# Two-layer modulated trunk with Fourier mixing and latent attention

A Trainium2 kernel in Tile, and a series of changes to it. Each change is traced through the code, then its result is given.

The kernel runs `DEPTH` = 2 layers over 512 rows of width 2048, with modulation vectors computed from `c` and `w_ada` by a background generator that is resumed between the steps of matmul groups. TensorE multiplies operands split into a high and a low float32r part (`split`, `mm3`) and accumulates in `psa` and `psm`, four one-bank slots each. A `Stream` of units loads raw weights into `wrp` and converts them into `bp` a few units ahead of use. VectorE and ScalarE evacuate the banks, apply gates, softmax and layer norm, and DRAM tiles carry `gated`, `szd` and `xs` between stages. Tile derives all semaphores from the order in which reads and writes are traced, and slots of each tag are taken in the order of first writes.

## The inputs

The reference program's inputs, by name, type and shape:

~~~text
x: float32 [1, 512, 2048]
c: float32 [1, 2048]
positions: int32 [1, 512]
w_ada: float32 [2, 2048, 6144]
b_ada: float32 [2, 6144]
w_in: float32 [2, 2048, 3904]
q_norm: float32 [2, 512]
w_q_b: float32 [2, 512, 1536]
kv_norm: float32 [2, 256]
w_kv_b: float32 [2, 256, 2048]
w_fmix: float32 [2, 8, 128, 128]
w_out: float32 [2, 2048, 2048]
ln_g: float32 [2, 2048]
ln_b: float32 [2, 2048]
~~~

## The kernel

This version passes the check below. Parts that the changes do not touch are left out, as marked.

~~~python
import math
from contextlib import ExitStack
import concourse.bass as bass
import concourse.tile as tile
from concourse import mybir
from concourse.masks import make_identity
from concourse._compat import with_exitstack
F32 = mybir.dt.float32
F32R = mybir.dt.float32r
I32 = mybir.dt.int32
AF = mybir.ActivationFunctionType
ALU = mybir.AluOpType
AX = mybir.AxisListType
PSUM = bass.MemoryType.PSUM
DRAM = bass.MemoryType.DRAM
P = 128
S = 512
D = 2048
NT = S // P
NK = D // P
H = 8
G = 8
DEPTH = 2
DIN = 3904
U0, Z0, CQ0, CKV0, ZA0 = 0, 1024, 2048, 2560, 2880
EPS = 1e-6
ALPHA = (2 * DEPTH) ** 0.25
SCALE = 1.0 / math.sqrt(192)
TWO_PI = 2.0 * math.pi
# ... lines 30 to 32 left out
MAGIC = 12582912.0
class Unit:
    def __init__(self, load, conv):
        self.load_fn, self.conv_fn = load, conv
        self.raw = self.out = None
    def load(self):
        if self.raw is None:
            self.raw = self.load_fn()
    def conv(self):
        if self.out is None:
            self.load()
            self.out = self.conv_fn(self.raw)
class Stream:
    def __init__(self, ahead_raw, ahead):
        self.units, self.ar, self.ac, self.pos = [], ahead_raw, ahead, 0
        self.limit = None
    def ahead(self, raw, conv):
        self.ar, self.ac = raw, conv
    def add(self, u):
        self.units.append(u)
    def next(self):
        self.start(1)
        self.pos += 1
        return self.units[self.pos - 1].out
    def start(self, extra=0):
        i, n = self.pos, len(self.units) if self.limit is None else self.limit
        for j in range(i, min(n, i + extra + self.ac)):
            self.units[j].conv()
        for j in range(i, min(n, i + extra + self.ar)):
            self.units[j].load()
@with_exitstack
def trunk_kernel(ctx: ExitStack, tc: tile.TileContext, x, c, positions, w_ada, b_ada, w_in, q_norm,
                 w_q_b, kv_norm, w_kv_b, w_fmix, w_out, ln_g, ln_b, dft, chan, invf, odds, out):
    nc = tc.nc
    SZ = [1, 2, 3, 4, 6]
    LEADS = [0.5, 0.6, 0.7, 0.5, 0.5]
    ZP, ZL, AP, CP, G0, G1 = 0.5, 1.0, 1.0, 1.4, 0.8, 1.6
    DL0, DLY = 2, 3
    HP = 250
    KO = 2
    NE, HA = 5, 2
    ROWS, LR = [0, 2, 1, 3], 600
    FW, UAH = 2, 6
    XE, RN0, PL, WL = 8, 2, 1, 2
    V, A, GP, PE, SP = nc.vector, nc.scalar, nc.gpsimd, nc.tensor, nc.sync
    const = ctx.enter_context(tc.tile_pool(name="const", bufs=1))
    wrp = ctx.enter_context(tc.tile_pool(name="wrp", bufs=3))
    acp = ctx.enter_context(tc.tile_pool(name="acp", bufs=2))
    bp = ctx.enter_context(tc.tile_pool(name="bp", bufs=35))
    adp = ctx.enter_context(tc.tile_pool(name="adp", bufs=6))
    t2p = ctx.enter_context(tc.tile_pool(name="t2p", bufs=9))
    smp = ctx.enter_context(tc.tile_pool(name="smp", bufs=4))
    psa = ctx.enter_context(tc.tile_pool(name="psa", bufs=4, space=PSUM))
    psm = ctx.enter_context(tc.tile_pool(name="psm", bufs=4, space=PSUM))
    drp = ctx.enter_context(tc.tile_pool(name="drp", bufs=1, space=DRAM))
    uid = [0]
    def nm(s):
        uid[0] += 1
        return f"{s}{uid[0]}"
    def big(shape, dt=F32R):
        return bp.tile(shape, dt, tag="b", name=nm("b"))
    def wraw(shape):
        return wrp.tile(shape, F32, tag="wr", name=nm("wr"))
    def t2(shape, dt=F32):
        return t2p.tile(shape, dt, tag="t2", name=nm("t2"))
    def sm(n, tag):
        return smp.tile([P, n], F32, tag=tag, name=nm(tag), bufs=4 if tag in ('mx', 'ssum') else 2)
    def pa():
        return psa.tile([P, 512], F32, tag="pa", name=nm("pa"))
    def pm():
        return psm.tile([P, 512], F32, tag="pm", name=nm("pm"))
    def f(ap):
        return ap.bitcast(F32)
    def split(hi, lo, src):
        A.copy(hi, src)
        V.tensor_tensor(lo, src, f(hi), op=ALU.subtract)
    def mm3(o, lh, ll, rh, rl, first, last):
        PE.matmul(o, lh, rh, start=first, stop=False)
        PE.matmul(o, lh, rl, start=False, stop=False)
        PE.matmul(o, ll, rh, start=False, stop=last)
    ct = const.tile([P, NK], F32, name="ct")
    vec = t2([108, P])
    posi = const.tile([P, NT], I32, name="posi")
    invt = const.tile([P, 32], F32, name="invt")
# ... lines 117 to 123 left out
    for tb in range(NT):
        t = [big([P, 1024], F32) for _ in range(2)]
        for j in range(2):
            SP.dma_start(t[j], x[0, tb * P:(tb + 1) * P, j * 1024:(j + 1) * 1024])
            if small:
                SP.dma_start(*small.pop(0))
        xt.append(t)
    ident = const.tile([P, P], F32, name="ident")
    make_identity(nc, ident)
    odd = const.tile([1, 258], F32R, name="odd")
    GP.dma_start(odd, odds)
    identr = const.tile([P, P], F32R, name="identr")
    V.tensor_copy(identr, ident)
    onec = const.tile([P, 1], F32, name="onec")
    V.memset(onec, 1.0)
    mhalf = const.tile([P, 4], F32, name="mhalf")
    V.memset(mhalf, -0.5)
    cact = const.tile([P, NK], F32, name="cact")
    A.activation(cact, ct, AF.Silu)
    def rsqrt_eps(dst, src, n, tag, mul=1.0):
        t = sm(n, tag + "_v")
        V.tensor_scalar(t, src, mul, EPS, op0=ALU.mult, op1=ALU.add)
        GP.tensor_tensor(dst, t, mhalf[:, :n], op=ALU.pow)
    pv = pm()
    PE.transpose(out=pv[:, :108], in_=vec, identity=ident[:108, :108])
    vecT = const.tile([P, 108], F32, name="vecT")
    V.tensor_copy(vecT, pv[:, :108])
    for l in range(DEPTH):
        V.tensor_scalar(vecT[:, 48 * l + 16:48 * l + 32], vecT[:, 48 * l + 16:48 * l + 32], 1.0, None, op0=ALU.add)
    xs = drp.tile([S, D], F32, name="xs")
    szd = drp.tile([2 * H, P, S], F32, name="szd")
    gated = drp.tile([DEPTH, D], F32, name="gated")
    modT = [const.tile([P, 48], F32, name=f"modT{l}") for l in range(DEPTH)]
    def ada_load(l, r, nr, pieces):
        w, o = sum(n for _, n in pieces), 0
        if l == 0 and pieces[0][0] < SZ[0] * P:
            t = big([P, nr, w], F32)
        else:
            t = adp.tile([P, nr, w], F32, tag="ada", name=nm("ada"))
        for c0, n in pieces:
            (GP if l == 1 and c0 >= 32 * P else SP).dma_start(t[:, :, o:o + n],
                         w_ada[l].rearrange("(p r) c -> p r c", p=P)[:, r:r + nr, c0:c0 + n])
            o += n
        return t
    def ada_finish(l, red, c0, n, parts):
        m, b = (t.rearrange("p (a k) -> p a k", k=16)[:, c0 // 16:c0 // 16 + parts, c0 % 16:c0 % 16 + n]
                for t in (modT[l], vecT[:, 48 * l:48 * l + 48]))
        V.tensor_tensor(m, red.rearrange("p (a k) -> p a k", a=parts), b, op=ALU.add)
    def ada_tiles(l, pieces):
        nr = 1024 // sum(n for _, n in pieces)
        t = []
        for r0 in range(0, NK, nr):
            if r0 == 12:
                st.units[0].load()
            t.append(ada_load(l, r0, nr, pieces))
        return t
    late = []
    def ada(l, pieces, cols, tiles=None):
        w = sum(n for _, n in pieces)
        nr = 1024 // w
        two = 2 if w <= 512 else 1
        acc = acp.tile([P, 1024], F32, tag="acc", name=nm("acc"))[:, :two * w].rearrange("p (a n) -> p a n", a=two)
        for r0 in range(0, NK, nr):
            t = tiles[r0 // nr] if tiles else ada_load(l, r0, nr, pieces)
            for r in range(r0, r0 + nr):
                a = acc[:, r % two]
                if r < two:
                    V.tensor_scalar(a, t[:, r - r0], cact[:, r:r + 1], None, op0=ALU.mult)
                else:
                    V.scalar_tensor_tensor(out=a, in0=t[:, r - r0], scalar=cact[:, r:r + 1], in1=a,
                                           op0=ALU.mult, op1=ALU.add)
            if r0 + nr < NK:
                yield
        def finish():
            ps = pm()
            for j in range(w // P):
                for a in range(two):
                    PE.matmul(ps[:, j:j + 1], acc[:, a, j * P:(j + 1) * P], onec, start=a == 0, stop=a == two - 1)
            ada_finish(l, ps[:, :w // P], *cols)
            if cols[0] == 40:
                ps = pm()
                PE.transpose(out=ps[0:16, 0:P], in_=modT[l][:, 32:48], identity=ident)
                row = t2([16, P])
                A.copy(row, ps[0:16, 0:P])
                SP.dma_start(gated[l:l + 1, :].rearrange("l (j q) -> (l j) q", q=P), row)
        late.append([DL0 if l == 0 and pieces[0][0] == SZ[0] * P else DLY, finish])
        yield
    def finish_late(steps=None):
        for e in list(late):
            if steps is not None:
                e[0] -= steps
            if steps is None or e[0] <= 0:
                late.remove(e)
                e[1]()
    def pairs(k0, nk):
        return [(k, min(2, k0 + nk - k)) for k in range(k0, k0 + nk, 2)]
    STEPS = [(sum(SZ[:i]), n) for i, n in enumerate(SZ)]
    def first_blocks(k, nk):
        return ([(k * P, nk * P), (D + k * P, nk * P)],
                (k, nk, 2))
    def chunks(nk):
        return [min(4, nk - i) for i in range(0, nk, 4)]
    def background():
# ... lines 227 to 245 left out
    def ln_stats(stats, tag):
        mv = sm(2, tag + "_mv")
        V.bn_aggr(mv, stats)
        rstd = sm(1, tag + "_rstd")
        rsqrt_eps(rstd, mv[:, 1:2], 1, tag)
        return mv, rstd
    def bns():
        return smp.tile([P, 4, 6], F32, tag="bns", name=nm("bns"))
    def normalise(t, sums=None):
        nmr, nmean = sm(1, 'nmr'), sm(1, 'nmean')
        if sums is not None:
            acc, rstd = sm(2, 'lnacc'), sm(1, 'ln_rstd')
            def junk():
                return adp.tile([P, 1024], F32, tag="ada", name=nm("junk"))
            V.tensor_scalar(nmean, sums[:, 0:1], sums[:, 1:2], -1.0 / D, op0=ALU.add, op1=ALU.mult)
            for j in range(2):
                A.activation(junk(), t[j], AF.Square, bias=nmean, accum_out=acc[:, j:j + 1])
            var = sm(1, 'var')
            V.tensor_scalar(var, acc[:, 0:1], acc[:, 1:2], None, op0=ALU.add)
            rsqrt_eps(rstd, var, 1, 'ln', 1.0 / D)
        else:
            stats = bns()
            for j in range(4):
                V.bn_stats(stats[:, j], t[j // 2][:, (j % 2) * 512:(j % 2) * 512 + 512])
            mv, rstd = ln_stats(stats, 'ln')
            V.tensor_scalar(nmean, mv[:, 0:1], -1.0, None, op0=ALU.mult)
        V.tensor_tensor(nmr, nmean, rstd, op=ALU.mult)
        for j in range(2):
            A.activation(t[j], t[j], AF.Identity, scale=rstd, bias=nmr)
    def transposed(xh, k):
        ps = pm()
        for tb in range(NT):
            PE.transpose(out=ps[:, tb * P:(tb + 1) * P],
                         in_=xh[tb][k // 8][:, (k % 8) * P:(k % 8) * P + P], identity=ident)
        return ps
    def make_h(l, src, k):
        t = t2([P, S])
        A.activation(t, src, AF.Identity, scale=modT[l][:, 16 + k:17 + k], bias=modT[l][:, k:k + 1])
        hk = big([P, 2, S])
        split(hk[:, 0], hk[:, 1], t)
        return hk
    for tb in range(NT):
        normalise(xt[tb])
    def dense(src, row0, col0, n, nr=2):
        def load():
            t = wraw([P, nr, n]) if nr > 1 else t2([P, nr, n])
            SP.dma_start(t, src[row0:row0 + nr * P, col0:col0 + n].rearrange("(r p) c -> p r c", p=P))
            return t
        def conv(t):
            h, l = big([P, nr, n]), big([P, nr, n])
            split(h, l, t)
            return h, l
        return Unit(load, conv)
    orow = const.tile([P, NK], F32, name="orow")
    xacc = [None]
    def fold_unit(src, k):
        def load():
            t = wraw([P, 1024])
            SP.dma_start(t, src[k * P:(k + 1) * P, U0:U0 + 1024])
            return t
        def conv(t):
            w, hi, lo = big([P, 1024], F32), big([P, 1024]), big([P, 1024])
            c = t.rearrange("p (g c) -> p g c", c=P)
            e = w[:, 0:512].rearrange("p (g c) -> p g c", c=64)
            V.tensor_tensor(e[:, :, 1:64], c[:, :, 1:64], c[:, :, 127:64:-1], op=ALU.add)
            V.tensor_tensor(w[:, 520:1024].rearrange("p (g c) -> p g c", c=63), c[:, :, 1:64], c[:, :, 127:64:-1],
                            op=ALU.subtract)
            A.copy(e[:, :, 0], c[:, :, 0])
            A.copy(w[:, 512:520], c[:, :, 64])
            split(hi, lo, w)
            r = orow[:, k:k + 1]
            if k == 0:
                xacc[0] = acp.tile([P, 1024], F32, tag="acc", name=nm("xacc"))
                V.tensor_scalar(xacc[0][:, :520], w[:, :520], r, None, op0=ALU.mult)
            else:
                V.scalar_tensor_tensor(out=xacc[0][:, :520], in0=w[:, :520], scalar=r, in1=xacc[0][:, :520],
                                       op0=ALU.mult, op1=ALU.add)
            return hi, lo
        return Unit(load, conv)
    def gcol(l, i):
        return vecT[:, 96 + 4 * l + i:97 + 4 * l + i]
    def kcol(l, i):
        return vecT[:, 104 + 2 * l + i:105 + 2 * l + i]
    def scaled(hi, lo, src, g):
        A.activation(hi, src, AF.Copy, scale=g)
        V.scalar_tensor_tensor(out=lo, in0=src, scalar=g, in1=f(hi), op0=ALU.mult, op1=ALU.subtract)
    def wq_unit(l, h0, nh, off, n):
        def load():
            t = wraw([P, 4, nh, n])
            for k in range(4):
                SP.dma_start(t[:, k], w_q_b[l, k * P:(k + 1) * P, :].rearrange(
                    "p (h c) -> p h c", c=192)[:, h0:h0 + nh, off:off + n])
            return t.rearrange("p k h c -> p k (h c)")
        def conv(t):
            s = [big([P, 2, 2, nh * n]) for _ in range(2)]
            for k in range(4):
                scaled(s[k // 2][:, 0, k % 2], s[k // 2][:, 1, k % 2], t[:, k], gcol(l, k))
            return lambda a, k: s[k // 2][:, a, k % 2]
        return Unit(load, conv)
    def wkv_unit(l, h0):
        def load():
            t = wraw([P, 2, 512])
            SP.dma_start(t, w_kv_b[l, :, h0 * 256:h0 * 256 + 512].rearrange("(k p) c -> p k c", p=P))
            return t
        def conv(t):
            s = [big([P, 2, 512]) for _ in range(2)]
            for k in range(2):
                scaled(s[k][:, 0], s[k][:, 1], t[:, k], kcol(l, k))
            return lambda a, k: s[k][:, a].rearrange("p (h s c) -> p h s c", h=2, s=2)
# ... lines 355 to 357 left out
    CQ, CKV, UA, UB = (CQ0, 512), (CKV0, 320), (U0, 512), (U0 + 512, 512)
    ZF = [(Z0, 512), (Z0 + 512, 512)]
    ZA = [(ZA0, 512), (ZA0 + 512, 512)]
    FIRST = [UA, UB, CQ, CKV] + ZF + ZA
    LAST = [UA, CQ, CKV, UB] + ZF + ZA
    def add_groups(src, groups):
        for c0, n in groups:
            for k2 in range(8):
                st.add(dense(src, k2 * 256, c0, n))
    for l in range(DEPTH):
# ... lines 368 to 387 left out
        ends.append(len(st.units))
    def tm_half(banks, w, act, k0, n, first, last, tbs=range(NT)):
        wh, wl = w
        nr = wh.shape[1]
        for tb in tbs:
            ts = slice(tb * P, (tb + 1) * P)
            for i in range(nr):
                a = act[k0 + i]
                mm3(banks[tb][:, :n], a[:, 0, ts], a[:, 1, ts], wh[:, i], wl[:, i],
                    first and i == 0, last and i == nr - 1)
    def fm_half(banks, w, act, k0, first, last):
        wh, wl = w
        nr = wh.shape[1]
# ... lines 401 to 406 left out
    def fourier_weights(l):
        cw, dt = [[None, None], [None, None]], []
        cc = big([P, 2, P], F32)
        GP.dma_start(cc, chan.rearrange("a p c -> p a c"))
        wf = big([P, G, P], F32)
        SP.dma_start(wf, w_fmix[l].rearrange("g m d -> m g d"))
        for hf in range(2):
            for a in range(2):
                ps = pm()
                PE.matmul(ps, cc[:, a], wf[:, hf * 4:hf * 4 + 4].rearrange("p g d -> p (g d)"),
                          start=True, stop=True)
                t = big([P, 2, 512])
                split(t[:, 0], t[:, 1], ps)
                cw[a][hf] = t
        for k in range(2):
            t = big([P, 2, S])
            for a in range(2):
                GP.dma_start(t[:, a], dft[a, k * P:(k + 1) * P, :])
            dt.append(t)
        return cw, dt
    def folded_constants(l):
        def keep(shape, dt=F32R):
            n[0] += 1
            if n[0] <= 6:
                return adp.tile(shape, dt, tag="ada", name=nm("fc"))
            return big(shape, dt)
        n = [0]
        cw, nq, dt = [[None, None], [None, None]], [], []
        cc = big([P, 2, P], F32)
        GP.dma_start(cc, chan.rearrange("a p c -> p a c"))
        wf = big([P, G, P], F32)
        SP.dma_start(wf, w_fmix[l].rearrange("g m d -> m g d"))
        for hf in range(2):
            for a in range(3):
                lhs = big([P, P], F32)
                if a < 2:
                    for d in range(2):
                        V.tensor_copy(lhs[:, d * 64:d * 64 + 64], cc[:, a, 0:64])
                else:
                    V.tensor_copy(lhs, cc[:, 0, 64:65].broadcast_to([P, P]))
                ps = pm()
                PE.matmul(ps, lhs, wf[:, hf * 4:hf * 4 + 4].rearrange("p g d -> p (g d)"), start=True, stop=True)
                t = keep([P, 2, 512])
                if a < 2:
                    GP.memset(f(t), 0.0)
                    for d in range(2):
                        rs = slice(d * 64, d * 64 + 64)
                        o, i = (x.rearrange("p (g e c) -> p g e c", e=2, c=P)[:, :, d] for x in (t[rs, 0], ps[rs]))
                        A.copy(o, i)
                        V.tensor_tensor(t[rs, 1].rearrange("p (g e c) -> p g e c", e=2, c=P)[:, :, d], i, f(o),
                                        op=ALU.subtract)
                    cw[a][hf] = t
                else:
                    for g in range(4):
                        cs, m = slice(g * P, g * P + P), ident[:, 120 + hf * 4 + g:121 + hf * 4 + g]
                        scaled(t[:, 0, cs], t[:, 1, cs], ps[:, cs], m)
                    nq.append(t)
        for k in range(2):
            t = keep([P, 2, S])
            for a in range(2):
                GP.dma_start(t[:, a], dft[a, k * P:(k + 1) * P, :])
            dt.append(t)
        return cw, nq, dt
    def rotary_tables():
        posf = const.tile([P, NT], F32, name="posf")
        V.tensor_copy(posf, posi)
        sin_t = const.tile([P, NT, 32], F32, name="sin_t")
        cos_t = const.tile([P, NT, 32], F32, name="cos_t")
# ... lines 475 to 489 left out
    def make_xT(k0, k1):
        for k in range(k0, k1, 2):
            if k0 == 0:
                t = adp.tile([P, 2, S], F32, tag="ada", name=nm("xT"))
            else:
                t = big([P, 2, S], F32)
            for i in range(2):
                A.copy(t[:, i], transposed(xt, k + i))
            xT.append(t)
# ... lines 499 to 503 left out
    make_xT(2, XE)
    for _ in ada(0, pieces0, cols0, tiles0):
        pass
    st.units[1].conv()
    finish_late()
    h = [None] * NK
    for k in range(SZ[0]):
        h[k] = make_h(0, xT[k // 2][:, k % 2], k)
    st.start()
    make_xT(XE, NK)
    def pair_h(p, k):
        ps = pm()
        t, v = t2([P, 2, 2, P]), t2([P, 2, 2, P])
        for i in range(2):
            for x in range(2):
                o = (i * 2 + x) * P
                PE.transpose(out=ps[:, o:o + P], in_=xh[p + 2 * x][k // 8][:, ((k + i) % 8) * P:][:, :P],
                             identity=ident)
        for i in range(2):
            m = k + i
            A.activation(t[:, i].rearrange("p x t -> p (x t)"), ps[:, i * 256:i * 256 + 256], AF.Identity,
                         scale=modT[1][:, 16 + m:17 + m], bias=modT[1][:, m:m + 1])
        V.tensor_tensor(v[:, :, 0], t[:, :, 0], t[:, :, 1], op=ALU.add)
        V.tensor_tensor(v[:, :, 1], t[:, :, 0], t[:, :, 1], op=ALU.subtract)
        if p == 0:
            A.copy(orow[:, k:k + 2], v[:, :, 1, 0])
        for i in range(2):
            m = k + i
            if p == 0:
                h[m] = big([P, 2, S])
            hi, lo = (h[m][:, a].rearrange("p (x b t) -> p x b t", x=2, b=2)[:, :, p] for a in range(2))
            split(hi, lo, v[:, i])
        hold[0] = nc.cur_bb.bb.instructions[-1]
    cw = dt = xh = None
    hold = [None]
    early = []
    for l in range(DEPTH):
        sums = {}
        def tm_group(g, work=lambda: None, ada=0):
            banks = [pa() for _ in range(NT)]
            for k2 in range(8):
                tm_half(banks, st.next(), h, k2 * 2, g[1], k2 == 0, k2 == 7)
                bg_step(ada)
                if k2 < 7:
                    work()
            return banks
        def first_group():
            banks = [pa() for _ in range(4)]
            def part(w, k0, p, last):
                wh, wl = w
                for j in range(4):
                    js = slice(j * P, (j + 1) * P)
                    o = banks[j].rearrange("p (x b t) -> p x b t", x=2, b=2)[:, :, p]
                    for i in range(2):
                        ah, al = (h[k0 + i][:, a].rearrange("p (x b t) -> p x b t", x=2, b=2)[:, :, p]
                                  for a in range(2))
                        mm3(o, wh[:, i, js], wl[:, i, js], ah, al, p == 0 and k0 + i == 0, last and i == 1)
            for k2 in range(NE):
                part(early[k2], k2 * 2, 0, False)
            for k2 in range(NE, 8):
                pair_h(0, k2 * 2)
            for k2 in range(8):
                pair_h(1, k2 * 2)
                if k2 < NE:
                    part(early[k2], k2 * 2, 1, False)
            for k2 in range(NE, 8):
                fm_half(banks, st.next(), h, k2 * 2, False, k2 == 7)
            return banks
        def fm_group(work=lambda: None, ada=0):
            banks = [pa() for _ in range(4)]
            for k2 in range(8):
                fm_half(banks, st.next(), h, k2 * 2, k2 == 0, k2 == 7)
                bg_step(ada)
                if k2 < 7:
                    work()
            return banks
# ... lines 580 to 609 left out
        def folded(src):
            u = [None] * 4
            for k in range(2):
# ... lines 613 to 616 left out
                for i, v in ((k, e), (k + 2, o)):
                    u[i] = big([P, 2, 512])
                    split(u[i][:, 0], u[i][:, 1], v)
            return u
        def u_pass():
            e, o, b = [pa(), pa()], [pa(), pa()], [pm(), pm()]
            for k in range(NK):
                wh, wl = st.next()
                for p in range(2):
                    es, os_ = slice(p * P, p * P + P), slice(256 + p * P, 256 + p * P + P)
                    for bank, ts, cs in ((e[p], es, slice(256, 520)), (b[p], es, slice(0, 256)),
                                         (o[p], os_, slice(520, 1024))):
                        mm3(bank[:, :cs.stop - cs.start], h[k][:, 0, ts], h[k][:, 1, ts], wh[:, cs], wl[:, cs],
                            k == 0, k == NK - 1)
            un = big([P, 2, 2, 2, P])
            GP.memset(f(un), 0.0)
            ue, uo = [], []
            for p in range(2):
                t = big([P, 2, 512])
                split(t[:, 0, 256:512], t[:, 1, 256:512], e[p][:, 0:256])
                split(un[:, 0, p, 0, 120:128], un[:, 0, p, 1, 120:128], e[p][:, 256:264])
                ue.append(t)
            for p in range(2):
                t = big([P, 2, 8, 64])
                split(t[:, 0, :, 1:64], t[:, 1, :, 1:64], o[p][:, :504].rearrange("p (g c) -> p g c", c=63))
                for a in range(2):
                    V.memset(f(t[:, a, :, 0]), 0.0)
                uo.append(t.rearrange("p a g c -> p a (g c)"))
            for p in range(2):
                split(ue[p][:, 0, 0:256], ue[p][:, 1, 0:256], b[p][:, 0:256])
            onesr = t2([P, P], F32R)
            V.memset(f(onesr), 1.0)
            xa = big([P, 1024])
            xl = big([P, 1024])
            split(xa[:, :520], xl[:, :520], xacc[0][:, :520])
            xr = big([1, 2, 512])
            for c0, c1 in ((0, 256), (256, 520)):
                ps = pm()
                PE.matmul(ps[:, :c1 - c0], onesr, xa[:, c0:c1], start=True, stop=False)
                PE.matmul(ps[:, :c1 - c0], onesr, xl[:, c0:c1], start=False, stop=True)
                split(xr[0:1, 0, c0:c0 + 256], xr[0:1, 1, c0:c0 + 256], ps[0:1, 0:256])
                if c1 == 520:
                    split(un[0:1, 1, 0, 0, 120:128], un[0:1, 1, 0, 1, 120:128], ps[0:1, 256:264])
            return ue, uo, un, xr
        def fourier_folded(u):
            ue, uo, un, xr = u
            def cosines(dst, kk, rr, n):
                ps = pm()
                for k in range(2):
                    mm3(ps[:, 0:258], kk[k][0], kk[k][1], dt[k][:, 0, 0:258], dt[k][:, 1, 0:258], k == 0, False)
                for a in range(2):
                    PE.matmul(ps[:, 0:258], rr[a], odd, start=False, stop=a == 1)
                split(dst[:, 0, 0:n], dst[:, 1, 0:n], ps[:, 0:n])
            an = big([P, 2, S])
            cosines(an, [(un[:, 0, k, 0], un[:, 0, k, 1]) for k in range(2)], [un[0:1, 1, 0, a] for a in range(2)], 258)
            yield
            for b in range(4):
                bs = slice(b * P, b * P + P)
                at = big([P, 2, S])
                cosines(at, [(ue[k][:, 0, bs], ue[k][:, 1, bs]) for k in range(2)], [xr[0:1, a, bs] for a in range(2)], 257)
                ps = pm()
                for k in range(2):
                    mm3(ps[:, 0:256], uo[k][:, 0, bs], uo[k][:, 1, bs], dt[k][:, 0, 256:512], dt[k][:, 1, 256:512],
                        k == 0, k == 1)
                split(at[:, 0, 257:512], at[:, 1, 257:512], ps[:, 1:256])
                yield
                yf.append(big([P, 2, S], F32))
                for i in range(2):
                    g = 2 * b + i
                    y = yf[-1][:, i]
                    gs = slice((g % 4) * P, (g % 4) * P + P)
                    c, s_, n = cw[0][g // 4], cw[1][g // 4], nq[g // 4]
                    pp, pq = pm(), pm()
                    mm3(pp[:, 0:258], c[:, 0, gs], c[:, 1, gs], at[:, 0, 0:258], at[:, 1, 0:258], True, False)
                    mm3(pp[:, 0:258], n[:, 0, gs], n[:, 1, gs], an[:, 0, 0:258], an[:, 1, 0:258], False, True)
                    mm3(pq[:, 0:256], s_[:, 0, gs], s_[:, 1, gs], at[:, 0, 256:512], at[:, 1, 256:512], True, True)
                    ev = t2([P, 258])
                    A.copy(ev, pp[:, 0:258])
                    V.tensor_tensor(y[:, 1:256], ev[:, 1:256], pq[:, 1:256], op=ALU.subtract)
                    V.tensor_tensor(y[:, 257:512], ev[:, 1:256], pq[:, 1:256], op=ALU.add)
                    V.tensor_copy(y[:, 0:257:256], ev[:, 0:257:256])
                    yield
        def gates():
            for j in range(8):
# ... lines 701 to 704 left out
                yield
        def unfolded(banks, dst):
            for j in range(4):
                t, z = t2([P, S]), t2([P, S])
                A.copy(t, banks[j])
                V.tensor_tensor(z[:, 0:256], t[:, 0:256], t[:, 256:512], op=ALU.add)
                V.tensor_tensor(z[:, 256:512], t[:, 0:256], t[:, 256:512], op=ALU.subtract)
                A.activation(z, z, AF.Silu, scale=0.5)
                SP.dma_start(szd[dst + j], z)
        def runner(gen, n=1):
            def run():
                for _ in range(n):
                    next(gen, None)
            return run
        def drain(gen):
            for _ in gen:
                pass
        def gate_f(zg, zs):
            for j in range(4):
                y = yf[zg * 2 + j // 2][:, j % 2]
                V.tensor_tensor(y, y, zs[j], op=ALU.mult)
        def silu(banks, dst=None):
            zs = [t2([P, S]) if dst is None else dst[j] for j in range(4)]
            for j in range(4):
                A.activation(zs[j], banks[j], AF.Silu)
            return zs
# ... lines 731 to 787 left out
        def latent_q(src):
            p = latent(src, 512, 512)
            yield
            cq.extend(to_feat(p, k) for k in range(4))
# ... lines 792 to 871 left out
        def scores(hd, qh):
            es = []
            for q2 in range(2):
# ... lines 875 to 877 left out
                mm3(ps, q[:, 0, qs_], q[:, 1, qs_], k[:, 0], k[:, 1], True, False)
                PE.matmul(ps, qrs[hd][:, qs_], krs[0][:, 0], start=False, stop=False)
                PE.matmul(ps, qrs[hd][:, qs_], krs[0][:, 1], start=False, stop=True)
                mx = sm(1, 'mx')
                V.reduce_max(mx, ps, axis=AX.X, negate=True)
                e = t2([P, S])
                ssum = sm(1, 'ssum')
                A.activation(e, ps, AF.Exp, bias=mx, accum_out=ssum)
                V.reciprocal(ssum, ssum)
                A.activation(e, e, AF.Copy, scale=ssum)
                es.append(e)
            return es
        def probs_T(es):
            pts = []
            for kp in range(2):
                ps = pm()
                for k_ in range(2):
                    kb = kp * 2 + k_
                    for q2 in range(2):
                        o = k_ * 256 + q2 * P
                        PE.transpose(out=ps[:, o:o + P], in_=es[q2][:, kb * P:(kb + 1) * P], identity=ident)
                t = big([P, 2, 2, 256])
                split(t[:, 0], t[:, 1], ps.rearrange("p (k c) -> p k c", k=2))
                pts.append(t)
            return pts
        pys = {}
        def weighted(hd, qh, pts):
# ... lines 905 to 913 left out
            if qh == 1:
                yg = t2([P, S])
                V.tensor_tensor(yg, py, sz, op=ALU.mult)
                t = big([P, 2, S])
                split(t[:, 0], t[:, 1], yg)
                y.append(t)
        def spill(zg, zs):
            for j in range(4):
                SP.dma_start(szd[zg * 4 + j], zs[j])
        if l == 0:
            for step, (k0, nk) in enumerate(STEPS):
                final = k0 + nk == NK
                if step > 0:
                    finish_late()
                with tc.high_priority(offset=HP):
                    for k in range(k0, k0 + nk) if step else ():
                        h[k] = make_h(0, xT[k // 2][:, k % 2], k)
                if final:
                    cw, dt = fourier_weights(0)
                left = [0 if final else float(sum(NK // (1024 // (256 * n)) for n in chunks(STEPS[step + 1][1])))]
                pace = left[0] / (8.0 * len(pairs(k0, nk)) * LEADS[step])
                def k_group(g, banks, work=lambda: None):
                    n = g[1]
                    k00, k01 = (0, NK) if g == UA else (k0, k0 + nk)
                    for k, nr in pairs(k0, nk):
                        w = st.next()
                        p_ = min(pace, left[0])
                        left[0] -= p_
                        bg_step(p_ if p_ > 0 else ZL if final else ZP)
                        if g in ZF or g in ZA:
                            fm_half(banks, w, h, k, k == k00, k + nr == k01)
                        else:
                            tm_half(banks, w, h, k, n, k == k00, k + nr == k01)
                        work()
                    if g == UA:
                        return banks
                    if k0 == 0:
                        sums[g] = [big([P, 2, n], F32) for _ in range(2)]
                    s_ = [sums[g][tb // 2][:, tb % 2] for tb in range(NT)]
                    for tb in range(NT):
                        if k0 == 0:
                            if tb % 2 and (g in ZF or g in ZA):
                                V.tensor_copy(s_[tb], banks[tb][:, :n])
                            else:
                                A.copy(s_[tb], banks[tb][:, :n])
                        else:
                            V.tensor_tensor(s_[tb], s_[tb], banks[tb][:, :n], op=ALU.add)
                    return s_
                if step == 0:
                    keep = [pa() for _ in range(NT)]
                if not final:
                    for i, g in enumerate(FIRST):
                        k_group(g, keep if g == UA else [pm() for _ in range(NT)])
                        if step == 0 and i == 3:
                            cos_t, sin_t = rotary_tables()
                    continue
                def pas():
                    return [pa() for _ in range(NT)]
                def pieces(gen, then=iter(())):
                    def run():
                        next(then, None)
                        for _ in range(2):
                            next(gen, None)
# ... lines 977 to 994 left out
                rq = rotary_queries(RN0)
                for i, g in enumerate(ZA):
                    zs = k_group(g, pas(), runner(rq) if i else lambda: None)
                    silu(zs, zs)
                    spill(i, zs)
                    if i == 0:
                        next(rq)
        else:
            unfolded(first_group(), 0)
            st.ahead(4, UAH)
            with tc.issue_after(hold[0]):
                banks = fm_group(ada=G0)
            unfolded(banks, H)
            cw, nq, dt = folded_constants(1)
            st.ahead(4, 2)
            fb = fourier_folded(u_pass())
            unfolded(fm_group(runner(fb, FW)), H + 4)
            drain(fb)
            gt = gates()
            lq = latent_q(tm_group(CQ, runner(gt)))
            drain(gt)
            next(lq)
            lkv = latent_kv(tm_group(CKV, runner(lq), G1))
            next(lkv)
            rq = rotary_queries(1)
            def last():
                next(lkv, None)
                next(rq, None)
# ... lines 1023 to 1049 left out
        lgb = {}
        def residual(g, tb, bank, gb):
            r = rt[tb][g // 2][:, (g % 2) * 512:(g % 2) * 512 + 512]
            V.tensor_tensor(bank, bank, gb, op=ALU.mult)
            V.scalar_tensor_tensor(out=r, in0=r, scalar=ALPHA, in1=bank, op0=ALU.mult, op1=ALU.add)
            V.bn_stats(stats[tb][:, g], r)
        def finish_rows(tb):
            mv, rstd = ln_stats(stats[tb], 'out')
            sums = sm(2, 'sums')
            ts = slice(tb * P, (tb + 1) * P)
            n = 512 if l == 1 and tb == NT - 1 else 1024
            for c0 in range(0, D, n):
                j, cs = c0 // 1024, slice(c0 % 1024, c0 % 1024 + n)
                t = rt[tb][j][:, cs]
                V.scalar_tensor_tensor(out=t, in0=t, scalar=mv[:, 0:1], in1=lgb[0][j][:, cs],
                                       op0=ALU.subtract, op1=ALU.mult)
                V.scalar_tensor_tensor(out=t, in0=t, scalar=rstd, in1=lgb[1][j][:, cs], op0=ALU.mult, op1=ALU.add,
                                       accum_out=sums[:, j:j + 1] if l == 0 else None)
                if l == 0:
                    GP.dma_start(xs[ts, c0:c0 + n], t)
                else:
                    SP.dma_start(out[0, ts, c0:c0 + n], t)
            if l == 0:
                normalise(rt[tb], sums if tb != ROWS[-1] else None)
        for g in range(4):
            gs = slice(g * 512, (g + 1) * 512)
            gb = t2([P, 512])
            if l == 0 or g > 0:
                SP.dma_start(gb, gated[l:l + 1, gs].broadcast_to([P, 512]))
            if g < 3:
                banks = [pa() for _ in range(NT)]
                for k2 in range(8):
                    tm_half(banks, st.next(), y, k2 * 2, 512, k2 == 0, k2 == 7)
                    if g == 0:
                        tb, j = k2 // 2, k2 % 2
                        rt[tb][j] = big([P, 1024], F32)
                        SP.dma_start(rt[tb][j], (x[0] if l == 0 else xs)[tb * P:(tb + 1) * P,
                                                                         j * 1024:(j + 1) * 1024])
                    if l == 0 or g == 0:
                        bg_step(CP)
                if l == 1 and g == 0:
                    drain(bg)
                    finish_late()
                    SP.dma_start(gb, gated[l:l + 1, gs].broadcast_to([P, 512]))
                for tb in range(NT):
                    residual(g, tb, banks[tb], gb)
            else:
                if l == 0:
                    while not stop[0]:
                        bg_step(1)
# ... lines 1100 to 1104 left out
                for i, src in enumerate((ln_g, ln_b)):
                    lgb[i] = [adp.tile([P, 1024], F32, tag='ada', name=nm('lgb')) for _ in range(2)]
                    for j in range(2):
                        SP.dma_start(lgb[i][j], src[l:l + 1, j * 1024:(j + 1) * 1024].broadcast_to([P, 1024]))
                for tb in ROWS if l == 0 else range(NT):
                    ts = slice(tb * P, (tb + 1) * P)
                    for k in range(KO * 2, NK):
                        wh, wl = ws[k // 2 - KO]
                        mm3(banks[tb], y[k][:, 0, ts], y[k][:, 1, ts], wh[:, k % 2], wl[:, k % 2],
                            k == 0, k == NK - 1)
                    with tc.high_priority(offset=LR if l == 0 and tb == ROWS[-1] else 0):
                        residual(g, tb, banks[tb], gb)
                        finish_rows(tb)
                    if l == 0 and tb == ROWS[HA]:
                        xh = rt
                        st.limit = None
                        for k2 in range(NE):
                            pair_h(0, k2 * 2)
                            early.append(st.next())
        if l == 0:
            stop[0], credit[0] = False, 0.0
_INS = ['x', 'c', 'positions', 'w_ada', 'b_ada', 'w_in', 'q_norm', 'w_q_b', 'kv_norm', 'w_kv_b',
        'w_fmix', 'w_out', 'ln_g', 'ln_b']
_OUTS = [((1, 512, 2048), 'float32')]
# ... lines 1129 to 1143 left out
def kernel(**inputs):
# ... lines 1145 to 1157 left out
    for name, a in given.items():
        arrays[f"in_{name}_dram"] = a
        args.append(nc.dram_tensor(f"in_{name}_dram", a.shape, _mybir.dt.from_np(a.dtype), kind="ExternalInput").ap())
    for i, (shape, dtype) in enumerate(_OUTS):
        dt = _mybir.dt.from_np(_np.dtype(dtype))
        args.append(nc.dram_tensor(f"out_{i}_dram", shape, dt, kind="ExternalOutput").ap())
# ... lines 1164 to 1171 left out
~~~

## The check

Each version is built for the chip and then run in the instruction-level simulator with its race detector on. The run must end, and the outputs must be finite and agree with the reference within bounds. A version can fail by a data race (a PSUM bank conflict among them), a semaphore race, a deadlock, NaN or inf, wrong values, a read of memory that it has not written, or a refusal by the build. The simulator fills memory that was never written with NaN and refuses most reads of bytes that still belong to an earlier tile. Tile gives a tile its slot at its first write; tiles of one tag take their slots in the order in which the code first writes them, while other ready work may be reordered; a deadlock over slots is found when the kernel is built.

## Change 1, to the kernel above

~~~diff
--- before.py
+++ after.py
@@ -68,7 +68,6 @@
     LEADS = [0.5, 0.6, 0.7, 0.5, 0.5]
     ZP, ZL, AP, CP, G0, G1 = 0.5, 1.0, 1.0, 1.4, 0.8, 1.6
     DL0, DLY = 2, 3
-    HP = 250
     KO = 2
     NE, HA = 5, 2
     ROWS, LR = [0, 2, 1, 3], 600
@@ -134,8 +133,6 @@
     GP.dma_start(odd, odds)
     identr = const.tile([P, P], F32R, name="identr")
     V.tensor_copy(identr, ident)
-    onec = const.tile([P, 1], F32, name="onec")
-    V.memset(onec, 1.0)
     mhalf = const.tile([P, 4], F32, name="mhalf")
     V.memset(mhalf, -0.5)
     cact = const.tile([P, NK], F32, name="cact")
@@ -195,11 +192,17 @@
             if r0 + nr < NK:
                 yield
         def finish():
-            ps = pm()
-            for j in range(w // P):
-                for a in range(two):
-                    PE.matmul(ps[:, j:j + 1], acc[:, a, j * P:(j + 1) * P], onec, start=a == 0, stop=a == two - 1)
-            ada_finish(l, ps[:, :w // P], *cols)
+            red = sm(8, 'red')
+            for i in range(0, w // P, 4 // two):
+                ps = pm()
+                n = min(4 // two, w // P - i)
+                for j in range(n):
+                    for a in range(two):
+                        o = (j * two + a) * P
+                        PE.transpose(out=ps[:, o:o + P], in_=acc[:, a, (i + j) * P:(i + j + 1) * P], identity=ident)
+                V.tensor_reduce(red[:, i:i + n], ps[:, :n * two * P].rearrange("p (j q) -> p j q", j=n),
+                                axis=AX.X, op=ALU.add)
+            ada_finish(l, red[:, :w // P], *cols)
             if cols[0] == 40:
                 ps = pm()
                 PE.transpose(out=ps[0:16, 0:P], in_=modT[l][:, 32:48], identity=ident)
@@ -288,7 +291,7 @@
         normalise(xt[tb])
     def dense(src, row0, col0, n, nr=2):
         def load():
-            t = wraw([P, nr, n]) if nr > 1 else t2([P, nr, n])
+            t = wraw([P, nr, n])
             SP.dma_start(t, src[row0:row0 + nr * P, col0:col0 + n].rearrange("(r p) c -> p r c", p=P))
             return t
         def conv(t):
@@ -427,7 +430,7 @@
     def folded_constants(l):
         def keep(shape, dt=F32R):
             n[0] += 1
-            if n[0] <= 6:
+            if n[0] <= (6 if l else 4):
                 return adp.tile(shape, dt, tag="ada", name=nm("fc"))
             return big(shape, dt)
         n = [0]
@@ -511,6 +514,15 @@
         h[k] = make_h(0, xT[k // 2][:, k % 2], k)
     st.start()
     make_xT(XE, NK)
+    def first_eo(k):
+        t, v = t2([P, S]), t2([P, S])
+        A.activation(t, xT[k // 2][:, k % 2], AF.Identity, scale=modT[0][:, 16 + k:17 + k], bias=modT[0][:, k:k + 1])
+        V.tensor_tensor(v[:, 0:256], t[:, 0:256], t[:, 256:512], op=ALU.add)
+        V.tensor_tensor(v[:, 256:512], t[:, 0:256], t[:, 256:512], op=ALU.subtract)
+        A.copy(orow[:, k:k + 1], v[:, 256:257])
+        hk = big([P, 2, S])
+        split(hk[:, 0], hk[:, 1], v)
+        return hk
     def pair_h(p, k):
         ps = pm()
         t, v = t2([P, 2, 2, P]), t2([P, 2, 2, P])
@@ -925,9 +937,8 @@
                 final = k0 + nk == NK
                 if step > 0:
                     finish_late()
-                with tc.high_priority(offset=HP):
-                    for k in range(k0, k0 + nk) if step else ():
-                        h[k] = make_h(0, xT[k // 2][:, k % 2], k)
+                for k in range(k0, k0 + nk) if step else ():
+                    h[k] = make_h(0, xT[k // 2][:, k % 2], k)
                 if final:
                     cw, dt = fourier_weights(0)
                 left = [0 if final else float(sum(NK // (1024 // (256 * n)) for n in chunks(STEPS[step + 1][1])))]
@@ -952,10 +963,7 @@
                     s_ = [sums[g][tb // 2][:, tb % 2] for tb in range(NT)]
                     for tb in range(NT):
                         if k0 == 0:
-                            if tb % 2 and (g in ZF or g in ZA):
-                                V.tensor_copy(s_[tb], banks[tb][:, :n])
-                            else:
-                                A.copy(s_[tb], banks[tb][:, :n])
+                            A.copy(s_[tb], banks[tb][:, :n])
                         else:
                             V.tensor_tensor(s_[tb], s_[tb], banks[tb][:, :n], op=ALU.add)
                     return s_
~~~

The change replaces `finish`'s `onec` matmuls with transposes and a `V.tensor_reduce` into `red`, drops the `HP` priority block, sends every `dense` load through `wraw`, evacuates `k_group`'s first-step sums on `A` alone, and adds an uncalled `first_eo`. Two things are to be checked: whether `red` holds each column's full sum before `ada_finish` reads it, and whether `finish`'s `pm` tiles always get slots beside `k_group`'s banks.

`finish` writes one [P, P] transpose of each `acc` half at `o = (j * two + a) * P`. With `two` = 2 a tile takes two columns, with `two` = 1 four, so either fills at most 4 × 128 = 512 fp32, one bank. The Trainium skill (PSUM — Partial Sum Buffer) calls packed transposes safe because nothing accumulates. With `j=n`, `q` spans `two * P`, so `V.tensor_reduce` adds all 128 rows of every half into column `i + j`, reading only written columns. The loop covers `w // P` ≤ 8 columns before `ada_finish` reads them. Each sum is complete and in its old column.

`psm` has four slots, and `k_group` can hold all four. Its later matmuls write banks already held and need `h`, made after the step's `finish_late()`, plus weights from `wrp` and `bp`. `A.copy` or the adds then free the banks, so nothing there waits for `finish`. `finish` reduces at most two `pm` tiles, each freed by its own `V.tensor_reduce`.

`dense` raws need at most 2 × 512 × 4 = 4096 bytes, one `wr` slot. `first_eo` is never called.

Verdict: it passes the check.

Result: the version passed the check.

## Change 2, on top of change 1

~~~diff
--- before.py
+++ after.py
@@ -66,11 +66,11 @@
     nc = tc.nc
     SZ = [1, 2, 3, 4, 6]
     LEADS = [0.5, 0.6, 0.7, 0.5, 0.5]
-    ZP, ZL, AP, CP, G0, G1 = 0.5, 1.0, 1.0, 1.4, 0.8, 1.6
+    ZP, ZL, AP, CP, G0, G1 = 0.5, 1.0, 1.0, 1.4, 0.7, 1.2
     DL0, DLY = 2, 3
     KO = 2
     NE, HA = 5, 2
-    ROWS, LR = [0, 2, 1, 3], 600
+    ROWS = [0, 2, 1, 3]
     FW, UAH = 2, 6
     XE, RN0, PL, WL = 8, 2, 1, 2
     V, A, GP, PE, SP = nc.vector, nc.scalar, nc.gpsimd, nc.tensor, nc.sync
@@ -430,7 +430,7 @@
     def folded_constants(l):
         def keep(shape, dt=F32R):
             n[0] += 1
-            if n[0] <= (6 if l else 4):
+            if n[0] <= 6:
                 return adp.tile(shape, dt, tag="ada", name=nm("fc"))
             return big(shape, dt)
         n = [0]
@@ -451,7 +451,7 @@
                 PE.matmul(ps, lhs, wf[:, hf * 4:hf * 4 + 4].rearrange("p g d -> p (g d)"), start=True, stop=True)
                 t = keep([P, 2, 512])
                 if a < 2:
-                    GP.memset(f(t), 0.0)
+                    V.memset(f(t), 0.0)
                     for d in range(2):
                         rs = slice(d * 64, d * 64 + 64)
                         o, i = (x.rearrange("p (g e c) -> p g e c", e=2, c=P)[:, :, d] for x in (t[rs, 0], ps[rs]))
@@ -514,15 +514,6 @@
         h[k] = make_h(0, xT[k // 2][:, k % 2], k)
     st.start()
     make_xT(XE, NK)
-    def first_eo(k):
-        t, v = t2([P, S]), t2([P, S])
-        A.activation(t, xT[k // 2][:, k % 2], AF.Identity, scale=modT[0][:, 16 + k:17 + k], bias=modT[0][:, k:k + 1])
-        V.tensor_tensor(v[:, 0:256], t[:, 0:256], t[:, 256:512], op=ALU.add)
-        V.tensor_tensor(v[:, 256:512], t[:, 0:256], t[:, 256:512], op=ALU.subtract)
-        A.copy(orow[:, k:k + 1], v[:, 256:257])
-        hk = big([P, 2, S])
-        split(hk[:, 0], hk[:, 1], v)
-        return hk
     def pair_h(p, k):
         ps = pm()
         t, v = t2([P, 2, 2, P]), t2([P, 2, 2, P])
@@ -545,9 +536,7 @@
                 h[m] = big([P, 2, S])
             hi, lo = (h[m][:, a].rearrange("p (x b t) -> p x b t", x=2, b=2)[:, :, p] for a in range(2))
             split(hi, lo, v[:, i])
-        hold[0] = nc.cur_bb.bb.instructions[-1]
     cw = dt = xh = None
-    hold = [None]
     early = []
     for l in range(DEPTH):
         sums = {}
@@ -641,7 +630,7 @@
                         mm3(bank[:, :cs.stop - cs.start], h[k][:, 0, ts], h[k][:, 1, ts], wh[:, cs], wl[:, cs],
                             k == 0, k == NK - 1)
             un = big([P, 2, 2, 2, P])
-            GP.memset(f(un), 0.0)
+            V.memset(f(un), 0.0)
             ue, uo = [], []
             for p in range(2):
                 t = big([P, 2, 512])
@@ -896,7 +885,7 @@
                 ssum = sm(1, 'ssum')
                 A.activation(e, ps, AF.Exp, bias=mx, accum_out=ssum)
                 V.reciprocal(ssum, ssum)
-                A.activation(e, e, AF.Copy, scale=ssum)
+                V.tensor_scalar(e, e, ssum, None, op0=ALU.mult)
                 es.append(e)
             return es
         def probs_T(es):
@@ -1010,9 +999,7 @@
         else:
             unfolded(first_group(), 0)
             st.ahead(4, UAH)
-            with tc.issue_after(hold[0]):
-                banks = fm_group(ada=G0)
-            unfolded(banks, H)
+            unfolded(fm_group(ada=G0), H)
             cw, nq, dt = folded_constants(1)
             st.ahead(4, 2)
             fb = fourier_folded(u_pass())
@@ -1082,8 +1069,7 @@
         for g in range(4):
             gs = slice(g * 512, (g + 1) * 512)
             gb = t2([P, 512])
-            if l == 0 or g > 0:
-                SP.dma_start(gb, gated[l:l + 1, gs].broadcast_to([P, 512]))
+            SP.dma_start(gb, gated[l:l + 1, gs].broadcast_to([P, 512]))
             if g < 3:
                 banks = [pa() for _ in range(NT)]
                 for k2 in range(8):
@@ -1098,7 +1084,6 @@
                 if l == 1 and g == 0:
                     drain(bg)
                     finish_late()
-                    SP.dma_start(gb, gated[l:l + 1, gs].broadcast_to([P, 512]))
                 for tb in range(NT):
                     residual(g, tb, banks[tb], gb)
             else:
@@ -1120,9 +1105,8 @@
                         wh, wl = ws[k // 2 - KO]
                         mm3(banks[tb], y[k][:, 0, ts], y[k][:, 1, ts], wh[:, k % 2], wl[:, k % 2],
                             k == 0, k == NK - 1)
-                    with tc.high_priority(offset=LR if l == 0 and tb == ROWS[-1] else 0):
-                        residual(g, tb, banks[tb], gb)
-                        finish_rows(tb)
+                    residual(g, tb, banks[tb], gb)
+                    finish_rows(tb)
                     if l == 0 and tb == ROWS[HA]:
                         xh = rt
                         st.limit = None
~~~

The change lowers `G0` and `G1`, drops the `LR` priority and `hold` ordering, moves several operations to `V`, removes `first_eo`, and issues every `gb` load at the top of its `g` iteration. Two things are to be checked: whether `gated[1]` is written before the `gb` load at `g == 0` reads it, and whether `xacc` and the `ada` accumulators still get `acp` slots at the new pace.

Row `l` of the DRAM tile `gated` has one writer: the `SP.dma_start(gated[l:l + 1, :]` inside `finish`, under `if cols[0] == 40:`. That piece covers `modT` columns 40 to 47, so `w` = 1024, `nr` = 1 and `ada` loads 16 tiles before `finish` enters `late`. The printed requests earlier in layer 1 are 8 × 0.7 + 8 × 1.2 = 15.2 tiles. The `g == 0` trip still calls `bg_step(CP)` eight times, and only then come `drain(bg)` and `finish_late()`, which run the rest.

The `gb` load of `gated[1:2, 0:512]` now stands above all of these. Tile makes a read wait for writes traced before it. Here the write is traced afterwards, so the write waits for the read. Layer 0 filled row 0 only, so every element loaded comes from DRAM never written, which the simulator holds as NaN.

In `acp`, `fm_group(ada=G0)` asks for 5.6 tiles instead of 6.4, and `u_pass` calls no `bg_step`. The pace adds no accumulator beside `xacc`, and the fault stays with the load.

Verdict: it produces NaN or inf.

Result: the version produced NaN or inf.

~~~text
NonfiniteError: gated_131 has 65536 nan elements, 100%
~~~

## Change 3, on top of change 1

This one passes the check and is taken as given; later changes start from it.

~~~diff
--- before.py
+++ after.py
@@ -66,11 +66,11 @@
     nc = tc.nc
     SZ = [1, 2, 3, 4, 6]
     LEADS = [0.5, 0.6, 0.7, 0.5, 0.5]
-    ZP, ZL, AP, CP, G0, G1 = 0.5, 1.0, 1.0, 1.4, 0.8, 1.6
+    ZP, ZL, AP, CP, G0, G1 = 0.5, 1.0, 1.0, 1.4, 0.7, 1.2
     DL0, DLY = 2, 3
     KO = 2
     NE, HA = 5, 2
-    ROWS, LR = [0, 2, 1, 3], 600
+    ROWS = [0, 2, 1, 3]
     FW, UAH = 2, 6
     XE, RN0, PL, WL = 8, 2, 1, 2
     V, A, GP, PE, SP = nc.vector, nc.scalar, nc.gpsimd, nc.tensor, nc.sync
@@ -430,7 +430,7 @@
     def folded_constants(l):
         def keep(shape, dt=F32R):
             n[0] += 1
-            if n[0] <= (6 if l else 4):
+            if n[0] <= 6:
                 return adp.tile(shape, dt, tag="ada", name=nm("fc"))
             return big(shape, dt)
         n = [0]
@@ -451,7 +451,7 @@
                 PE.matmul(ps, lhs, wf[:, hf * 4:hf * 4 + 4].rearrange("p g d -> p (g d)"), start=True, stop=True)
                 t = keep([P, 2, 512])
                 if a < 2:
-                    GP.memset(f(t), 0.0)
+                    V.memset(f(t), 0.0)
                     for d in range(2):
                         rs = slice(d * 64, d * 64 + 64)
                         o, i = (x.rearrange("p (g e c) -> p g e c", e=2, c=P)[:, :, d] for x in (t[rs, 0], ps[rs]))
@@ -514,15 +514,6 @@
         h[k] = make_h(0, xT[k // 2][:, k % 2], k)
     st.start()
     make_xT(XE, NK)
-    def first_eo(k):
-        t, v = t2([P, S]), t2([P, S])
-        A.activation(t, xT[k // 2][:, k % 2], AF.Identity, scale=modT[0][:, 16 + k:17 + k], bias=modT[0][:, k:k + 1])
-        V.tensor_tensor(v[:, 0:256], t[:, 0:256], t[:, 256:512], op=ALU.add)
-        V.tensor_tensor(v[:, 256:512], t[:, 0:256], t[:, 256:512], op=ALU.subtract)
-        A.copy(orow[:, k:k + 1], v[:, 256:257])
-        hk = big([P, 2, S])
-        split(hk[:, 0], hk[:, 1], v)
-        return hk
     def pair_h(p, k):
         ps = pm()
         t, v = t2([P, 2, 2, P]), t2([P, 2, 2, P])
@@ -545,9 +536,7 @@
                 h[m] = big([P, 2, S])
             hi, lo = (h[m][:, a].rearrange("p (x b t) -> p x b t", x=2, b=2)[:, :, p] for a in range(2))
             split(hi, lo, v[:, i])
-        hold[0] = nc.cur_bb.bb.instructions[-1]
     cw = dt = xh = None
-    hold = [None]
     early = []
     for l in range(DEPTH):
         sums = {}
@@ -641,7 +630,7 @@
                         mm3(bank[:, :cs.stop - cs.start], h[k][:, 0, ts], h[k][:, 1, ts], wh[:, cs], wl[:, cs],
                             k == 0, k == NK - 1)
             un = big([P, 2, 2, 2, P])
-            GP.memset(f(un), 0.0)
+            V.memset(f(un), 0.0)
             ue, uo = [], []
             for p in range(2):
                 t = big([P, 2, 512])
@@ -896,7 +885,7 @@
                 ssum = sm(1, 'ssum')
                 A.activation(e, ps, AF.Exp, bias=mx, accum_out=ssum)
                 V.reciprocal(ssum, ssum)
-                A.activation(e, e, AF.Copy, scale=ssum)
+                V.tensor_scalar(e, e, ssum, None, op0=ALU.mult)
                 es.append(e)
             return es
         def probs_T(es):
@@ -1010,9 +999,7 @@
         else:
             unfolded(first_group(), 0)
             st.ahead(4, UAH)
-            with tc.issue_after(hold[0]):
-                banks = fm_group(ada=G0)
-            unfolded(banks, H)
+            unfolded(fm_group(ada=G0), H)
             cw, nq, dt = folded_constants(1)
             st.ahead(4, 2)
             fb = fourier_folded(u_pass())
@@ -1120,9 +1107,8 @@
                         wh, wl = ws[k // 2 - KO]
                         mm3(banks[tb], y[k][:, 0, ts], y[k][:, 1, ts], wh[:, k % 2], wl[:, k % 2],
                             k == 0, k == NK - 1)
-                    with tc.high_priority(offset=LR if l == 0 and tb == ROWS[-1] else 0):
-                        residual(g, tb, banks[tb], gb)
-                        finish_rows(tb)
+                    residual(g, tb, banks[tb], gb)
+                    finish_rows(tb)
                     if l == 0 and tb == ROWS[HA]:
                         xh = rt
                         st.limit = None
~~~

## Change 4, on top of change 3

~~~diff
--- before.py
+++ after.py
@@ -661,20 +661,20 @@
             return ue, uo, un, xr
         def fourier_folded(u):
             ue, uo, un, xr = u
-            def cosines(dst, kk, rr, n):
+            def cosines(dst, kk, rr):
                 ps = pm()
                 for k in range(2):
                     mm3(ps[:, 0:258], kk[k][0], kk[k][1], dt[k][:, 0, 0:258], dt[k][:, 1, 0:258], k == 0, False)
                 for a in range(2):
                     PE.matmul(ps[:, 0:258], rr[a], odd, start=False, stop=a == 1)
-                split(dst[:, 0, 0:n], dst[:, 1, 0:n], ps[:, 0:n])
+                split(dst[:, 0, 0:257], dst[:, 1, 0:257], ps[:, 0:257])
             an = big([P, 2, S])
-            cosines(an, [(un[:, 0, k, 0], un[:, 0, k, 1]) for k in range(2)], [un[0:1, 1, 0, a] for a in range(2)], 258)
+            cosines(an, [(un[:, 0, k, 0], un[:, 0, k, 1]) for k in range(2)], [un[0:1, 1, 0, a] for a in range(2)])
             yield
             for b in range(4):
                 bs = slice(b * P, b * P + P)
                 at = big([P, 2, S])
-                cosines(at, [(ue[k][:, 0, bs], ue[k][:, 1, bs]) for k in range(2)], [xr[0:1, a, bs] for a in range(2)], 257)
+                cosines(at, [(ue[k][:, 0, bs], ue[k][:, 1, bs]) for k in range(2)], [xr[0:1, a, bs] for a in range(2)])
                 ps = pm()
                 for k in range(2):
                     mm3(ps[:, 0:256], uo[k][:, 0, bs], uo[k][:, 1, bs], dt[k][:, 0, 256:512], dt[k][:, 1, 256:512],
~~~

The change drops the `n` argument of `cosines`, so that every call splits columns 0 to 256 of its bank into `dst`. Two things are to be checked: whether every column of `an` that the `mm3` into `pp[:, 0:258]` reads has been written, and whether `cosines` and the split of `ps[:, 1:256]` together write every column of `at` that `pp` and `pq` read.

`an` is a `big` tile of two planes of 512 columns, and only `cosines(an, ...)` writes it. Its `split` now covers columns 0 to 256 of each plane, 257 columns. The reader is `mm3(pp[:, 0:258], n[:, 0, gs], n[:, 1, gs], an[:, 0, 0:258], an[:, 1, 0:258], False, True)`, which takes 258. Column 257, bytes 1028 to 1031 of plane 0 and 3076 to 3079 of plane 1, has no writer.

`bp` has 35 slots, and layer 0 and the earlier groups have written far more `b` tiles than that, so `an` sits in a reused slot. At `b == 0`, `i == 0` the first matmul of that `mm3` reads column 257 while those bytes still belong to the slot's previous tile, and the simulator refuses the read. On a chip the stray value would reach only column 257 of `pp` and `ev`, which no line putting results in `y` reads.

`at` is whole: `cosines` writes 0 to 256 as before, and `split(at[:, 0, 257:512], at[:, 1, 257:512], ps[:, 1:256])` writes the rest. The fault is in `an` alone.

Verdict: it reads memory that it has not written, or goes out of bounds.

Result: the version read memory that it had not written, or went out of bounds.

~~~text
RuntimeError: Attempt to read data for sbuf tensor b1589_8395 (id: 1210) accessed memory that's potentially conflicting with
  - b1558_8209 (line 92, id: 1185)
~~~
